# A change to a kernel

A Trainium2 kernel in Tile. Each change is traced through the code before it is run; then its result is given, and at the end why.

## The inputs

From the reference program:

~~~python
D_MODEL = 1024
BATCH = 1
SEQ = 1024
DEPTH = 1
DEC_BATCH = 1
DEC_SEQ = 1024
PAST_LEN = 128
D_CONV = D_MODEL
CONV_WIDTH = 3
GLA_HEADS = 4
GLA_DK = D_MODEL // 2
GLA_DV = D_MODEL
HEAD_K = GLA_DK // GLA_HEADS
HEAD_V = GLA_DV // GLA_HEADS
GATE_RANK = 16
GATE_TEMP = 16.0
CHUNK = 64
EPS = 1e-6
SPLIT_SIZES = (D_CONV, D_CONV, D_CONV, D_CONV,
               GLA_DK, GLA_DK, GLA_DV, GLA_DV,
               GATE_RANK, GATE_RANK,
               D_MODEL, D_MODEL)
N_IN = sum(SPLIT_SIZES)
kernel_name = 'hybrid_conv_gla_bidir_encoder'
_drawn_inputs = setup_inputs
def setup_inputs(seed: int = 0) -> dict:
    key = jax.random.key(seed)
    ks = jax.random.split(key, 24)
    f32 = jnp.float32
    nrm = lambda k, shape, s: jax.random.normal(k, shape, f32) * s
    return {
        'x_prompt': nrm(ks[0], (BATCH, SEQ, D_MODEL), 1.0),
        'x_sample': nrm(ks[1], (DEC_BATCH, DEC_SEQ, D_MODEL), 1.0),
        'c_prompt': nrm(ks[2], (BATCH, D_MODEL), 1.0),
        'c_sample': nrm(ks[3], (DEC_BATCH, D_MODEL), 1.0),
        'w_ada': nrm(ks[4], (DEPTH, D_MODEL, 3 * D_MODEL), 0.5 * D_MODEL ** -0.5),
        'b_ada': nrm(ks[5], (DEPTH, 3 * D_MODEL), 0.02),
        'norm_g': 1.0 + nrm(ks[6], (DEPTH, D_MODEL), 0.02),
        'w_in': nrm(ks[7], (DEPTH, D_MODEL, N_IN), D_MODEL ** -0.5),
        'conv_w': nrm(ks[8], (DEPTH, CONV_WIDTH, D_CONV), CONV_WIDTH ** -0.5),
        'conv_b': nrm(ks[9], (DEPTH, D_CONV), 0.02),
        'w_gate_f': nrm(ks[10], (DEPTH, GATE_RANK, GLA_DK), GATE_RANK ** -0.5),
        'b_gate_f': 1.0 + nrm(ks[11], (DEPTH, GLA_DK), 0.5),
        'w_gate_b': nrm(ks[12], (DEPTH, GATE_RANK, GLA_DK), GATE_RANK ** -0.5),
        'b_gate_b': 1.0 + nrm(ks[13], (DEPTH, GLA_DK), 0.5),
        'gla_norm_g': 1.0 + nrm(ks[14], (DEPTH, GLA_DV), 0.02),
        'w_a_out': nrm(ks[15], (DEPTH, D_CONV, D_MODEL), D_CONV ** -0.5),
        'w_b_out': nrm(ks[16], (DEPTH, GLA_DV, D_MODEL), GLA_DV ** -0.5),
        'w_out': nrm(ks[17], (DEPTH, D_MODEL, D_MODEL), D_MODEL ** -0.5),
        'final_norm_g': 1.0 + nrm(ks[18], (D_MODEL,), 0.02),
    }
def setup_inputs(seed=0):
    import zlib
    import numpy as np
    out = dict(_drawn_inputs(seed))
    spreads = {}
    factors = {'b_ada': 3.341,
     'norm_g': 7.175,
     'conv_b': 64.0,
     'w_gate_b': 28.408,
     'gla_norm_g': 64.0,
     'final_norm_g': 8.321,
     'w_gate_f': 8.0,
     'b_gate_f': 8.0,
     'b_gate_b': 8.0,
     'w_b_out': 2.79}
    for name, (base, spread) in spreads.items():
        noise = np.random.default_rng([zlib.crc32(name.encode()), seed]).standard_normal(out[name].shape)
        drawn = base * np.exp(spread * noise) if base else spread * noise
        out[name] = __import__('jax').numpy.asarray(drawn.astype(out[name].dtype))
    for name, factor in factors.items():
        out[name] = (out[name] * factor).astype(out[name].dtype)
    return out
~~~

## The kernel

This version passes the check below.

~~~python
from contextlib import ExitStack
from itertools import chain
import numpy as np
import concourse.bass as bass
import concourse.tile as tile
from concourse import mybir
from concourse.masks import make_identity
from concourse._compat import with_exitstack
F32 = mybir.dt.float32
F32R = mybir.dt.float32r
U8 = mybir.dt.uint8
AF = mybir.ActivationFunctionType
ALU = mybir.AluOpType
P = 128
D = 1024
KT = D // P
L = 1024
TB = L // P
HALF = 512
NH = 4
DV = 256
RANK = 16
EPS = 1e-6
LEVELS = (1, 2, 4, 8, 16, 32, 64)
MASKED = (1, 2, 4, 8, 16)
DEEP = 41.0
W_AB, W_AC, W_AX, W_AZ, W_Q, W_K, W_V, W_BZ, W_MA, W_MB, W_A, W_B, W_ADA, W_GATE = (
    0, 8, 16, 24, 32, 36, 40, 48, 56, 64, 72, 80, 88, 104)
NTILES = 112
NBIG, NSMALL, NW, NRAW = 10, 8, 2, 3
V_C, V_NG, V_CB, V_GG, V_CW, V_BF, V_BB, V_ADA = 0, 16, 24, 32, 40, 64, 68, 72
NVEC = 96
def sub_ap(t, off, dims):
    a = t[:, :] if len(t.shape) == 2 else t[:, :, :]
    return bass.AP(a.tensor, a.offset + off, [list(a.ap[0])] + [list(x) for x in dims])
@with_exitstack
def encoder_kernel(ctx, tc, x_p, x_s, x_t, weights, w_lr, w_gate, w_out, vectors, b_gate, final_norm_g, masks, y_p, y_s):
    nc = tc.nc
    xs = [x_p[0], x_s[0]]
    ys = [y_p[0], y_s[0]]
    w_out = w_out[0]
    const = ctx.enter_context(tc.tile_pool(name="const", bufs=1))
    sb = ctx.enter_context(tc.tile_pool(name="sb", bufs=1))
    psd = ctx.enter_context(tc.tile_pool(name="psd", bufs=4, space=bass.MemoryType.PSUM))
    psl = ctx.enter_context(tc.tile_pool(name="psl", bufs=2, space=bass.MemoryType.PSUM))
    psm = ctx.enter_context(tc.tile_pool(name="psm", bufs=2, space=bass.MemoryType.PSUM))
    dram = ctx.enter_context(tc.tile_pool(name="dram", bufs=1, space=bass.MemoryType.DRAM))
    def big(name, dtype=F32, shape=(P, 2, L)):
        return sb.tile(list(shape), dtype, name=name, tag="big", bufs=NBIG)
    def small(name, dtype=F32, shape=(P, L)):
        return sb.tile(list(shape), dtype, name=name, tag="small", bufs=NSMALL)
    def dense_ps():
        return psd.tile([P, HALF], F32, name="ps")
    def level_ps():
        return psl.tile([P, HALF], F32, name="pl")
    def misc_ps():
        return psm.tile([P, HALF], F32, name="pm")
    ident = const.tile([P, P], F32, name="ident")
    make_identity(nc, ident)
    vecs = const.tile([P, NVEC], F32, name="vecs")
    mod = const.tile([P, KT, 2, 2], F32, name="mod")
    s1 = const.tile([P, KT, 2], F32, name="s1")
    nbg = const.tile([P, 8], F32, name="nbg")
    consts = const.tile([P, 8], F32, name="consts")
    mhalf, eps = consts[:, :4], consts[:, 4:5]
    nc.vector.memset(mhalf, -0.5)
    nc.vector.memset(eps, EPS)
    ones = const.tile([P, P], F32R, name="ones")
    nc.vector.tensor_scalar(out=ones, in0=ident, scalar1=0.0, scalar2=1.0, op0=ALU.mult, op1=ALU.add)
    scs = const.tile([P, KT, 4], F32R, name="scs")
    sv = const.tile([5, 2, P], F32, name="sv")
    mk = const.tile([P, len(MASKED), P], U8, name="mk")
    hh = sb.tile([P, KT, L], F32R, name="hh")
    hl = sb.tile([P, KT, L], F32R, name="hl")
    ta_d = [dram.tile([KT, P, L], F32, name=f"ta_d{s}") for s in range(2)]
    ob_d = [dram.tile([KT, P, L], F32, name=f"ob_d{s}") for s in range(2)]
    mg_d = [dram.tile([P, KT, L], F32, name=f"mg_d{s}") for s in range(2)]
    r1_d = dram.tile([P, L], F32, name="r1_d")
    gb_d = dram.tile([2, P, D], F32, name="gb_d")
    def staged(src, shape=(P, L), queue=lambda load: None):
        raw = sb.tile(list(shape), F32, name="raw", tag="raw", bufs=NRAW)
        queue(nc.sync.dma_start(out=raw, in_=src))
        return raw
    def split(hi, lo, raw, engine):
        high = nc.scalar.copy(out=hi, in_=raw)
        engine.tensor_sub(out=lo, in0=raw, in1=hi.bitcast(F32))
        return high
    def load_w(i, shape=(KT, P), w=None, **kw):
        with tc.high_priority(offset=30):
            if w is None:
                w = sb.tile([P, 2, *shape], F32R, name="w", tag="w", bufs=NW)
            raw = staged(weights[i].rearrange("p (k c) -> p k c", c=shape[1]), (P, *shape), **kw)
            split(w[:, 0], w[:, 1], raw, nc.vector)
        return w[:, 0], w[:, 1]
    def product(out, terms, first=True, last=True):
        n = len(terms)
        for i, ((ahi, alo), (bhi, blo)) in enumerate(terms):
            nc.tensor.matmul(out, ahi, bhi, start=(first and i == 0), stop=False)
            nc.tensor.matmul(out, ahi, blo, start=False, stop=False)
            nc.tensor.matmul(out, alo, bhi, start=False, stop=(last and i == n - 1))
    def mm3(out, lhs, rhs, ks=range(KT), first=True, last=True):
        product(out, [(lhs(k), rhs(k)) for k in ks], first, last)
    def h_act(k, sl):
        return hh[:, k, sl], hl[:, k, sl]
    def halves(i, use, act=h_act, w=None):
        hi, lo = w or load_w(i)
        for t in range(2):
            sl = slice(t * HALF, (t + 1) * HALF)
            ps = dense_ps()
            for ks in (range(KT // 2), range(KT // 2, KT)):
                mm3(ps, lambda k: (hi[:, k, :], lo[:, k, :]), lambda k: act(k, sl), ks=ks,
                    first=(ks[0] == 0), last=(ks[0] > 0))
                if ks[0]:
                    use(ps, sl)
                yield
    def run(steps):
        for _ in steps:
            pass
    def rms_scale(ss, n, width, name):
        r = sb.tile([P, n], F32, name=name, bufs=2)
        nc.gpsimd.tensor_scalar(out=r, in0=ss, scalar1=1.0 / width, scalar2=EPS,
                                op0=ALU.mult, op1=ALU.add)
        nc.gpsimd.tensor_tensor(out=r, in0=r, in1=mhalf[:, :n], op=ALU.pow)
        return r
    def over_features(parts, out, first=True, last=True):
        for i, x in enumerate(parts):
            for t in range(2):
                nc.tensor.matmul(out(t), ones if x.dtype == F32R else ones.bitcast(F32), x[:, t * HALF:(t + 1) * HALF],
                                 start=(first and i == 0), stop=(last and i == len(parts) - 1))
    def token_scale(sums, out, tmp):
        for t in range(2):
            y, m = out[:, t * HALF:(t + 1) * HALF], tmp[:, t * HALF:(t + 1) * HALF]
            nc.scalar.activation(out=y, in_=sums[t], func=AF.Abs_reciprocal_sqrt, scale=1.0 / D, bias=eps)
            nc.scalar.activation(out=m, in_=y, func=AF.Square, scale=1.0 / 32.0)
            nc.vector.scalar_tensor_tensor(out=m, in0=sums[t], scalar=D * EPS, in1=m, op0=ALU.add, op1=ALU.mult)
            nc.vector.scalar_tensor_tensor(out=y, in0=m, scalar=3.0, in1=y, op0=ALU.subtract, op1=ALU.mult)
    def scale(s, f, x, r):
        nc.vector.scalar_tensor_tensor(out=x, in0=x, scalar=s1[:, f, s:s + 1], in1=r, op0=ALU.mult, op1=ALU.mult)
    def shift(s, f, x, sl):
        by = mod[:, f, 0, s:s + 1]
        nc.scalar.activation(out=hh[:, f, sl], in_=x, func=AF.Identity, bias=by)
        nc.vector.scalar_tensor_tensor(out=hl[:, f, sl], in0=x, scalar=by, in1=hh.bitcast(F32)[:, f, sl],
                                       op0=ALU.add, op1=ALU.subtract)
    order = []
    def after(later, sooner):
        tc.add_manual_dep(later.ins, sooner.ins.name, mybir.DependencyInfo(
            mybir.DependencyClass.NoSync, mybir.DependencyReason.DATA), reason="order")
    def queue(load):
        if order:
            after(load, order[-1])
        order.append(load)
    def ada(i, engines, queue=lambda load: None, silu=None):
        ps = misc_ps()
        for kg in range(2):
            raw = small("araw", shape=(P, 4, 2 * P))
            queue(nc.sync.dma_start(out=raw, in_=weights[i + kg].rearrange("p (k c) -> p k c", c=2 * P)))
            w = big("wa", F32R, (P, 2, 4, 2 * P))
            high = split(w[:, 0], w[:, 1], raw, engines[kg])
            if i + kg == W_ADA:
                after(high, silu)
            for k in range(4):
                for part in range(2):
                    nc.tensor.matmul(ps[:4, :2 * P], scs[:, 4 * kg + k, :], w[:, part, k, :],
                                     start=(kg + k + part == 0), stop=(kg * k * part == 3))
        return ps[:4, :2 * P], raw[:4, 0, :]
    def start():
        rows = small("rows", shape=(NVEC, P))
        queue(nc.sync.dma_start(out=rows, in_=vectors))
        vps = misc_ps()
        nc.tensor.transpose(out=vps[:, :NVEC], in_=rows, identity=ident[:NVEC, :NVEC])
        nc.vector.tensor_copy(out=vecs, in_=vps[:, :NVEC])
        nc.vector.tensor_scalar_mul(out=vecs[:, V_NG:V_NG + KT], in0=vecs[:, V_NG:V_NG + KT], scalar1=-0.5)
        nc.vector.tensor_scalar_mul(out=nbg, in0=vecs[:, V_BF:V_BF + 8], scalar1=-1.0 / 16.0)
        sc = sb.tile([P, 2, KT], F32, name="sc")
        silu = nc.scalar.activation(out=sc.rearrange("p s k -> p (s k)"), in_=vps[:, V_C:V_C + 16], func=AF.Sigmoid)
        nc.gpsimd.tensor_mul(out=sc.rearrange("p s k -> p (s k)"), in0=sc.rearrange("p s k -> p (s k)"),
                             in1=vecs[:, V_C:V_C + 16])
        sct = sc.rearrange("p s k -> p k s")
        nc.gpsimd.tensor_copy(out=scs[:, :, 0:2], in_=sct)
        nc.gpsimd.tensor_sub(out=scs[:, :, 2:4], in0=sct, in1=scs.bitcast(F32)[:, :, 0:2])
        sel = sb.tile([4, 2], F32, name="sel")
        nc.scalar.activation(out=consts[:, 5:6], in_=sc[:, 0, :1], func=AF.Abs_reciprocal_sqrt, bias=eps)
        nc.vector.tensor_add(out=sel, in0=ident[:4, 0:2], in1=ident[:4, 2:4])
        xT = [big("xT") for _ in range(KT // 2)]
        sums = [level_ps(), level_ps()]
        adds = []
        def tokens(i):
            sq = big("sq")
            for b in range(2):
                queue(nc.sync.dma_start(out=xT[i][:, b, :], in_=x_t[0, 2 * i + b]))
                nc.scalar.activation(out=sq[:, b, :], in_=xT[i][:, b, :], func=AF.Square)
            last = i == KT // 2 - 1
            if not last:
                adds.append(nc.vector.tensor_add(out=sq[:, 0, :], in0=sq[:, 0, :], in1=sq[:, 1, :]))
            over_features([sq[:, b, :] for b in range(1 + last)], lambda t: sums[t], i == 0, last)
        def feature(f):
            ps, mrow = ada(W_ADA + 2 * f, (nc.gpsimd if f == 1 else nc.vector, nc.gpsimd), queue, silu)
            yield
            if f == 0:
                after(nc.vector.tensor_copy(out=mrow, in_=ps), adds[-1])
            else:
                nc.scalar.copy(out=mrow, in_=ps)
            tp = misc_ps()
            for j in range(2):
                nc.tensor.matmul(tp[:, 2 * j:2 * j + 2], mrow[:, j * P:(j + 1) * P], sel, start=True, stop=True)
            nc.vector.tensor_tensor(out=mod[:, f], in0=tp[:, :4].rearrange("p (j s) -> p j s", s=2),
                                    in1=sub_ap(vecs, V_ADA + f, [[KT, 2], [0, 2]]), op=ALU.add)
            nc.vector.tensor_scalar(out=s1[:, f, :], in0=mod[:, f, 1, :], scalar1=1.0,
                                    scalar2=vecs[:, V_NG + f:V_NG + f + 1], op0=ALU.add, op1=ALU.mult)
            yield
        first = []
        def products(f, t):
            sl = slice(t * HALF, (t + 1) * HALF)
            for (hi, lo), ps in zip(first, banks):
                mm3(ps[t], lambda k: (hi[:, k, :], lo[:, k, :]), lambda k: h_act(k, sl), ks=[f],
                    first=(f == 0), last=(f == KT - 1))
        def weights_of(i):
            first.append(load_w((W_AC, W_AX, W_AZ)[i], w=big("wf", F32R, (P, 2, KT, P)) if i == 2 else None, queue=queue))
        features = chain(*[feature(f) for f in range(KT)])
        next(features)
        tokens(0)
        tokens(1)
        next(features)
        tokens(2)
        tokens(3)
        weights_of(0)
        rr = small("rr")
        token_scale(sums, rr, small("tmp"))
        weights_of(1)
        next(features)
        weights_of(2)
        banks = [[dense_ps(), dense_ps()], [dense_ps(), dense_ps()], [level_ps(), level_ps()]]
        def halves_of(f):
            for t in range(2):
                sl = slice(t * HALF, (t + 1) * HALF)
                x = xT[f // 2][:, f % 2, sl]
                scale(0, f, x, rr[:, sl])
                shift(0, f, x, sl)
                yield
        run(halves_of(0))
        next(features)
        for f in range(KT):
            ahead = halves_of(f + 1) if f + 1 < KT else iter(())
            for t in range(2):
                products(f, t)
                next(ahead, None)
                next(features, None)
        mf = small("mf", shape=(P, len(MASKED), P))
        nc.sync.dma_start(out=mf, in_=masks)
        nc.vector.tensor_copy(out=mk, in_=mf)
        return [[(b[t], slice(t * HALF, (t + 1) * HALF)) for t in range(2)] for b in banks]
    def gate_rows():
        grow = small("grow", shape=(5, D))
        for s in range(2):
            nc.vector.tensor_copy(out=sv[:, s, :], in_=ident[:5, s:s + 1].broadcast_to([5, P]))
            for i in (s + 2, 4):
                nc.vector.tensor_tensor(out=sv[:, s, :], in0=sv[:, s, :], in1=ident[:5, i:i + 1].broadcast_to([5, P]),
                                        op=ALU.add)
        for i in range(4):
            nc.vector.tensor_copy(out=grow[:4, i * 2 * P:(i + 1) * 2 * P], in_=ada(W_GATE + 2 * i, (nc.vector, nc.vector))[0])
            yield
        nc.sync.dma_start(out=grow[4:5, :], in_=b_gate)
        for s in range(2):
            gb = small("gb")
            for t in range(2):
                sl = slice(t * HALF, (t + 1) * HALF)
                gp = misc_ps()
                nc.tensor.matmul(gp, sv[:, s, :], grow[:, sl], start=True, stop=True)
                nc.vector.tensor_copy(out=gb[:, sl], in_=gp)
            nc.scalar.dma_start(out=gb_d[s], in_=gb)
            yield
    def prepare():
        acc = small("acc")
        for i in range(KT // 2):
            x = big("prep")
            nc.sync.dma_start(out=x, in_=x_t[1, 2 * i:2 * i + 2].rearrange("b p t -> p b t"))
            yield
            nc.scalar.activation(out=x, in_=x, func=AF.Square)
            if i == 0:
                nc.vector.tensor_add(out=acc, in0=x[:, 0, :], in1=x[:, 1, :])
            else:
                for b in range(2):
                    nc.vector.tensor_add(out=acc, in0=acc, in1=x[:, b, :])
            yield
        parts = big("sqp", F32R)
        split(parts[:, 0, :], parts[:, 1, :], acc, nc.vector)
        yield
        sums = [misc_ps(), misc_ps()]
        over_features((parts[:, 0, :], parts[:, 1, :]), lambda t: sums[t])
        token_scale(sums, acc, small("tmp"))
        nc.scalar.dma_start(out=r1_d, in_=acc)
        yield
    def refill(src, scaled):
        if scaled:
            rr = small("rr")
            nc.sync.dma_start(out=rr, in_=r1_d)
        for half in range(2):
            tiles = []
            for i in range(4 * half, 4 * half + 4, 2):
                raw = big("fill")
                nc.sync.dma_start(out=raw, in_=src[i:i + 2].rearrange("b p t -> p b t"))
                tiles += [(i + b, raw[:, b, :]) for b in range(2)]
            if scaled:
                for k, x in tiles:
                    scale(1, k, x, rr)
            if not half:
                yield
            for k, x in tiles:
                if scaled:
                    shift(1, k, x, slice(0, L))
                else:
                    split(hh[:, k, :], hl[:, k, :], x, nc.vector)
            yield
    def mixers(s, started):
        dense = chain(*[conv_tile(s, ct, started if ct == 0 else None) for ct in range(KT)])
        if started:
            for _ in range(10):
                next(dense)
        wgs = small("wgs", F32R, (96, 2, NH * P))
        lrs = small("lrs", F32R, (96, L))
        wraw = small("wraw", F32, (96, 2, NH * P))
        nc.sync.dma_start(out=wraw, in_=w_gate)
        whi = small("whi", F32R, (96, 2, NH * P))
        nc.vector.tensor_copy(out=whi, in_=wraw)
        nc.vector.tensor_copy(out=wgs[:64], in_=wraw[:64])
        nc.vector.tensor_sub(out=wgs[64:96], in0=wraw[64:96], in1=whi.bitcast(F32)[64:96])
        low_ranks(lrs)
        state = {}
        side = chain(prepare(), gate_rows()) if s == 0 else iter(())
        for h in range(NH):
            vals = values(state, h)
            next(vals)
            ahead = decays(state, h, wgs, lrs)
            for i, _ in enumerate(chain(queries(state, h), vals, gates_z(state, h))):
                if i % 3 == 0:
                    next(ahead, None)
                elif i % 6 == 1 and h:
                    next(side, None)
            run(ahead)
            for steps in attention(s, state, h):
                for _ in range(steps):
                    next(dense, None)
        run(dense)
        run(side)
    def low_ranks(lrs):
        raw = staged(w_lr, (P, KT, 2 * RANK))
        w = sb.tile([P, KT, 4 * RANK], F32R, name="wlr", tag="w", bufs=NW)
        split(w[:, :, :2 * RANK], w[:, :, 2 * RANK:], raw, nc.vector)
        lr = small("lr", shape=(2 * RANK, L))
        for t in range(2):
            sl = slice(t * HALF, (t + 1) * HALF)
            ps = dense_ps()
            for k in range(KT):
                for i, h in enumerate(h_act(k, sl)):
                    nc.tensor.matmul(ps[:4 * RANK], w[:, k, :], h, start=(k + i == 0), stop=(k * i == KT - 1))
            nc.scalar.copy(out=lr[:, sl], in_=ps[2 * RANK:4 * RANK])
            nc.vector.tensor_add(out=lr[:, sl], in0=ps[:2 * RANK], in1=lr[:, sl])
            nc.scalar.copy(out=lrs[:32, sl], in_=lr[:, sl])
            nc.vector.tensor_sub(out=lrs[32:64, sl], in0=lr[:, sl], in1=lrs.bitcast(F32)[:32, sl])
            nc.scalar.copy(out=lrs[64:96, sl], in_=lr[:, sl])
    def conv_tile(s, ct, started):
        pr, u, sg = small("pr"), small("u"), small("sg")
        w = [vecs[:, V_CW + 8 * i + ct:V_CW + 8 * i + ct + 1] for i in range(3)]
        def use_c(ps, sl):
            nc.scalar.copy(out=pr[:, sl], in_=ps)
        def use_x(ps, sl):
            nc.vector.tensor_mul(out=pr[:, sl], in0=ps, in1=pr[:, sl])
        def use_z(ps, sl):
            nc.scalar.activation(out=sg[:, sl], in_=ps, func=AF.Sigmoid)
            nc.vector.tensor_mul(out=sg[:, sl], in0=ps, in1=sg[:, sl])
            nc.gpsimd.tensor_mul(out=u[:, sl], in0=u[:, sl], in1=sg[:, sl])
        def use_b(ps, sl):
            nc.vector.tensor_mul(out=u[:, sl], in0=ps, in1=u[:, sl])
        def steps(n, wt, use):
            if started:
                for ps, sl in started[n]:
                    use(ps, sl)
                return iter(range(2))
            return halves(wt + ct, use)
        yield from steps(0, W_AC, use_c)
        yield from steps(1, W_AX, use_x)
        nc.vector.tensor_scalar(out=u, in0=pr, scalar1=w[1], scalar2=vecs[:, V_CB + ct:V_CB + ct + 1],
                                op0=ALU.mult, op1=ALU.add)
        for i, src, dst in ((0, slice(0, L - 1), slice(1, L)), (2, slice(1, L), slice(0, L - 1))):
            nc.vector.scalar_tensor_tensor(out=u[:, dst], in0=pr[:, src], scalar=w[i], in1=u[:, dst],
                                           op0=ALU.mult, op1=ALU.add)
        yield from steps(2, W_AZ, use_z)
        yield from halves(W_AB + ct, use_b)
        nc.scalar.dma_start(out=ta_d[s][ct], in_=u)
    def decays(state, h, wgs, lrs):
        t1, t2, t3 = big("t1"), big("t2"), big("t3")
        state["T", h] = t1
        for slot, d in ((1, 0), (0, 1)):
            i = 4 * d + h
            for t in range(2):
                sl = slice(t * HALF, (t + 1) * HALF)
                z = misc_ps()
                nc.tensor.matmul(z, wgs[:, d, h * P:(h + 1) * P], lrs[:, sl], start=True, stop=True)
                nc.scalar.activation(out=t1[:, slot, sl], in_=z, func=AF.Abs, bias=vecs[:, V_BF + i:V_BF + i + 1])
                nc.scalar.activation(out=t2[:, slot, sl], in_=z, func=AF.Relu, scale=-1.0 / 16.0, bias=nbg[:, i:i + 1])
            yield
        nc.scalar.activation(out=t1, in_=t1, func=AF.Exp, scale=-1.0)
        nc.scalar.activation(out=t1, in_=t1, func=AF.Ln, bias=1.0)
        nc.vector.scalar_tensor_tensor(out=t2, in0=t1, scalar=1.0 / 16.0, in1=t2, op0=ALU.mult, op1=ALU.add)
        yield
        nc.scalar.activation(out=t1, in_=t2, func=AF.Exp, scale=-1.0)
        nc.vector.tensor_scalar_max(out=t3, in0=t1, scalar1=float(np.exp(-DEEP)))
        nc.scalar.activation(out=t3, in_=t3, func=AF.Ln)
        yield
        nc.vector.scalar_tensor_tensor(out=t3, in0=t2, scalar=DEEP, in1=t3, op0=ALU.min, op1=ALU.add)
        nc.vector.scalar_tensor_tensor(out=t1, in0=t3, scalar=1.0, in1=t1,
                                       op0=ALU.subtract, op1=ALU.mult, reverse0=True)
        yield
    def queries(state, h):
        qk = state["qk", h] = big("qk")
        yield from halves(W_Q + h, lambda ps, sl: nc.scalar.mul(out=qk[:, 0, sl], in_=ps, mul=float(P) ** -0.5))
        yield from halves(W_K + h, lambda ps, sl: nc.scalar.copy(out=qk[:, 1, sl], in_=ps))
    def values(state, h):
        V = state["V", h] = big("Vh", F32R, (P, TB, DV)), big("Vl", F32R, (P, TB, DV))
        w = [load_w(W_V + 2 * h + kg, (4, DV), big("wv", F32R, (P, 2, 4, DV))) for kg in range(2)]
        yield
        for g in range(TB // 2):
            ps = psd.tile([P, 2, DV], F32, name="ps")
            for b in range(2):
                ts = slice((2 * g + b) * P, (2 * g + b + 1) * P)
                mm3(ps[:, b, :], lambda k: h_act(k, ts), lambda k: (w[k // 4][0][:, k % 4, :], w[k // 4][1][:, k % 4, :]))
                if b:
                    gs = slice(2 * g, 2 * g + 2)
                    split(V[0][:, gs, :], V[1][:, gs, :], ps, nc.vector)
                yield
    def gates_z(state, h):
        sz = state["sz", h] = big("sz")
        def use(j):
            def silu(ps, sl):
                nc.scalar.activation(out=sz[:, j, sl], in_=ps, func=AF.Sigmoid)
                nc.vector.tensor_mul(out=sz[:, j, sl], in0=ps, in1=sz[:, j, sl])
            return silu
        for j in range(2):
            yield from halves(W_BZ + 2 * h + j, use(j))
    def attention(s, state, h):
        T, qk = state["T", h], state["qk", h]
        qs, kr = qk[:, 0, :], qk[:, 1, :]
        Q, K = big("Q"), big("K")
        AT = small("AT", shape=(P, TB, P))
        nc.vector.tensor_mul(out=Q, in0=T, in1=qs.unsqueeze(1).broadcast_to([P, 2, L]))
        def level_products(km, qm):
            for g in range(2):
                pl = level_ps()
                for j in range(4):
                    c = 4 * g + j
                    nc.tensor.matmul(pl[:, j * P:(j + 1) * P], km[:, c * P:(c + 1) * P], qm(c), start=True, stop=True)
                yield slice(4 * g, 4 * g + 4), pl.rearrange("p (c t) -> p c t", t=P)
        nc.vector.tensor_mul(out=K[:, 0, :], in0=qs, in1=kr)
        for b in range(2):
            nc.vector.tensor_mul(out=sub_ap(K, L + b, [[2, HALF]]), in0=sub_ap(Q, b * (L + 1), [[2, HALF]]),
                                 in1=sub_ap(qk, L + 1 - b, [[2, HALF]]))
        X = big("Xh", F32R), big("Xl", F32R)
        split(*X, K, nc.vector)
        nc.scalar.copy(out=K[:, 0, :], in_=kr)
        nc.vector.tensor_copy(out=K[:, 1, :], in_=kr)
        yield 2
        def own_products(j):
            pls = [level_ps(), level_ps()]
            over_features([x[:, j, :] for x in X], lambda t: pls[t])
            for g in range(2):
                yield slice(4 * g, 4 * g + 4), pls[g].rearrange("p (c t) -> p c t", t=P)
        for cs, pl in own_products(0):
            nc.scalar.copy(out=AT[:, cs, :], in_=pl)
        for i, B in enumerate(LEVELS):
            n = L // (2 * B)
            if B == 1:
                products = own_products(1)
            else:
                km = small("km")
                nc.scalar.copy(out=sub_ap(km, 0, [[2 * B, n], [B, 2], [1, B]]),
                               in_=sub_ap(K, 0, [[2 * B, n], [L + B, 2], [1, B]]))
                products = level_products(km, lambda c: sub_ap(Q, c * P, [[2 * B, P // (2 * B)], [L + B, 2], [1, B]]))
            for cs, pl in products:
                if B in MASKED:
                    nc.vector.copy_predicated(out=AT[:, cs, :], mask=mk[:, i:i + 1, :].broadcast_to([P, 4, P]), data=pl)
                else:
                    for a in range(0, P, 2 * B):
                        lo_, hi_ = slice(a, a + B), slice(a + B, a + 2 * B)
                        nc.scalar.copy(out=AT[lo_, cs, hi_], in_=pl[lo_, :, hi_])
                        nc.scalar.copy(out=AT[hi_, cs, lo_], in_=pl[hi_, :, lo_])
            qv = sub_ap(Q, 0, [[L + B, 2], [2 * B, n], [1, B]])
            nc.vector.tensor_tensor(out=qv, in0=qv, in1=sub_ap(T, B, [[L - B, 2], [2 * B, n], [0, B]]), op=ALU.mult)
            for off_k, off_t in ((0, L + B), (L + B, 0)):
                kv = sub_ap(K, off_k, [[2 * B, n], [1, B]])
                nc.vector.tensor_tensor(out=kv, in0=kv, in1=sub_ap(T, off_t, [[2 * B, n], [0, B]]), op=ALU.mult)
            tv = sub_ap(T, 0, [[L, 2], [2 * B, n]])
            nc.vector.tensor_tensor(out=tv, in0=tv, in1=sub_ap(T, B, [[L, 2], [2 * B, n]]), op=ALU.mult)
            yield 2
        V, sz = state["V", h], state["sz", h]
        Td = sb.tile([P, 2, TB], F32, name="Td", bufs=2)
        nc.vector.tensor_copy(out=Td, in_=sub_ap(T, 0, [[L, 2], [P, TB]]))
        Qs = big("Qh", F32R), big("Ql", F32R)
        split(Qs[0], Qs[1], Q, nc.gpsimd)
        As = big("As", F32R, (P, 2, TB, P))
        split(As[:, 0], As[:, 1], AT, nc.vector)
        chunks = {0: (0, 1, 2, 3, 4, 5, 6), 1: (7, 6, 5, 4, 3, 2, 1)}
        kts = {}
        for d in (1, 0):
            kts[d] = big("kt", F32R, (P, 2, TB, P))
            for j0 in (0, 4):
                part = chunks[d][j0:j0 + 4]
                m = len(part)
                tp = misc_ps()
                for j, c in enumerate(part):
                    nc.tensor.transpose(out=tp[:, j * P:(j + 1) * P], in_=K[:, d, c * P:(c + 1) * P], identity=ident)
                split(kts[d][:, 0, j0:j0 + m, :], kts[d][:, 1, j0:j0 + m, :],
                      tp[:, :m * P].rearrange("p (j t) -> p j t", t=P), nc.vector)
            yield 1
        st = small("st", shape=(P, 4, DV))
        def states(d, out):
            prev = None
            for j0 in range(0, TB - 1, 2):
                ps = misc_ps()
                pair = chunks[d][j0:j0 + 2]
                for j, c in enumerate(pair):
                    product(ps[:, j * DV:(j + 1) * DV],
                            [((kts[d][:, 0, j0 + j, :], kts[d][:, 1, j0 + j, :]), (V[0][:, c, :], V[1][:, c, :]))])
                for j, c in enumerate(pair):
                    new = st[:, 2 * d + (j0 + j) % 2, :]
                    kv = ps[:, j * DV:(j + 1) * DV]
                    if prev is None:
                        nc.vector.tensor_copy(out=new, in_=kv)
                    else:
                        nc.vector.scalar_tensor_tensor(out=new, in0=prev, scalar=Td[:, 1 - d, c:c + 1], in1=kv,
                                                       op0=ALU.mult, op1=ALU.add)
                    prev = new
                    hi, lo = out(c + 1 - 2 * d)
                    split(hi, lo, new, nc.vector)
                yield
        SB = big("SBh", F32R, (P, TB, DV)), big("SBl", F32R, (P, TB, DV))
        for _ in states(1, lambda c: (SB[0][:, c, :], SB[1][:, c, :])):
            yield 1
        SF = big("SF", F32R, (P, 4, 2, DV))
        forward = states(0, lambda c: (SF[:, c % 4, 0, :], SF[:, c % 4, 1, :]))
        for c in range(TB):
            if c % 2 == 0:
                next(forward, None)
                yield 1
            if c % 4 == 0:
                ot = small("ot", shape=(P, 4, DV))
                ss = sb.tile([P, 4], F32, name="oss", bufs=2)
            b = c % 4
            cs = slice(c * P, (c + 1) * P)
            o = misc_ps()[:, :DV]
            terms = [((As[:, 0, c, :], As[:, 1, c, :]), (V[0][:, c, :], V[1][:, c, :]))]
            if c < TB - 1:
                terms.append(((Qs[0][:, 0, cs], Qs[1][:, 0, cs]), (SB[0][:, c, :], SB[1][:, c, :])))
            if c > 0:
                terms.append(((Qs[0][:, 1, cs], Qs[1][:, 1, cs]), (SF[:, c % 4, 0, :], SF[:, c % 4, 1, :])))
            product(o, terms)
            nc.scalar.activation(out=ot[:, b, :], in_=o, func=AF.Square, accum_out=ss[:, b:b + 1])
            nc.scalar.copy(out=ot[:, b, :], in_=o)
            if b != 3:
                continue
            yield 1
            r = rms_scale(ss, 4, DV, "ors")
            nc.vector.tensor_tensor(out=ot, in0=ot, in1=r.unsqueeze(2).broadcast_to([P, 4, DV]), op=ALU.mult)
            yield 1
            half = c // 4
            sl = slice(half * HALF, (half + 1) * HALF)
            for j in range(2):
                i = 2 * h + j
                tp = misc_ps()
                for b in range(4):
                    nc.tensor.transpose(out=tp[:, b * P:(b + 1) * P], in_=ot[:, b, j * P:(j + 1) * P], identity=ident)
                nc.vector.scalar_tensor_tensor(out=sz[:, j, sl], in0=tp, scalar=vecs[:, V_GG + i:V_GG + i + 1],
                                               in1=sz[:, j, sl], op0=ALU.mult, op1=ALU.mult)
                if half:
                    nc.scalar.dma_start(out=ob_d[s][i], in_=sz[:, j, :])
    def merge(s, src, scaled):
        def reload(src):
            tiles = []
            for k in range(KT):
                b = big("b", F32R)
                split(b[:, 0, :], b[:, 1, :], staged(src[k]), nc.vector)
                tiles.append(b)
            return lambda k, sl: (tiles[k][:, 0, sl], tiles[k][:, 1, sl])
        def gate(i):
            sg = small("sg")
            run(halves(W_MA + i, lambda ps, sl: nc.scalar.activation(out=sg[:, sl], in_=ps, func=AF.Sigmoid)))
            return sg
        gates = [gate(0), gate(1)]
        w = load_w(W_A)
        act = reload(ta_d[s])
        m1 = []
        for f in range(KT):
            if f < 4:
                if f % 2 == 0:
                    pair = big("m1")
                m1.append(pair[:, f % 2, :])
            else:
                m1.append(small("m1"))
            run(halves(W_A + f, lambda ps, sl: nc.vector.tensor_mul(out=m1[f][:, sl], in0=ps, in1=gates[f][:, sl]),
                       act, w if f == 0 else None))
            gates.append(gate(f + 2))
        w = load_w(W_B)
        act = reload(ob_d[s])
        for f in range(KT):
            g = gates[KT + f]
            def use(ps, sl):
                nc.vector.tensor_mul(out=g[:, sl], in0=ps, in1=g[:, sl])
                nc.gpsimd.tensor_add(out=g[:, sl], in0=m1[f][:, sl], in1=g[:, sl])
            run(halves(W_B + f, use, act, w))
            w = None
            nc.scalar.dma_start(out=mg_d[s][:, f, :], in_=g)
            if f + 2 < KT:
                gates.append(gate(KT + f + 2))
            if f == KT - 5:
                fill = refill(src, scaled)
            if f in (KT - 5, KT - 3, KT - 2):
                w = load_w(W_B + f + 1)
                next(fill)
    def final():
        fg = small("fg")
        nc.sync.dma_start(out=fg, in_=final_norm_g.unsqueeze(0).broadcast_to([P, D]))
        gb = [small("gb") for _ in range(2)]
        for s in range(2):
            nc.sync.dma_start(out=gb[s], in_=gb_d[s])
        for s in range(2):
            for tb in range(TB):
                ts = slice(tb * P, (tb + 1) * P)
                mg = big("mg", F32R, (P, 2, KT, P))
                split(mg[:, 0], mg[:, 1], staged(mg_d[s][:, :, ts], (P, KT, P)), nc.gpsimd)
                xy = big("xy")
                xt, y = xy[:, 0, :], xy[:, 1, :]
                nc.sync.dma_start(out=xt, in_=xs[s][ts, :])
                edges = (0, HALF, 3 * D // 4, D) if (s, tb) == (1, TB - 1) else (0, HALF, D)
                ss = sb.tile([P, 4], F32, name="ss", bufs=2)
                for i, (lo, hi) in enumerate(zip(edges, edges[1:])):
                    sl = slice(lo, hi)
                    ps = dense_ps()[:, :hi - lo]
                    mm3(ps, lambda k: (mg[:, 0, k, :], mg[:, 1, k, :]), lambda k: h_act(k, sl))
                    nc.vector.tensor_mul(out=y[:, sl], in0=ps, in1=gb[s][:, sl])
                    nc.vector.tensor_add(out=y[:, sl], in0=y[:, sl], in1=xt[:, sl])
                    nc.scalar.activation(out=xt[:, sl], in_=y[:, sl], func=AF.Square, scale=float(D) ** -0.5,
                                         accum_out=ss[:, i:i + 1])
                    if i:
                        nc.gpsimd.tensor_scalar(out=ss[:, i:i + 1], in0=ss[:, i:i + 1], scalar1=ss[:, i - 1:i],
                                                scalar2=EPS if hi == D else 0.0, op0=ALU.add, op1=ALU.add)
                r = sb.tile([P, 1], F32, name="rs", bufs=2)
                nc.gpsimd.tensor_tensor(out=r, in0=ss[:, i:i + 1], in1=mhalf[:, :1], op=ALU.pow)
                for t, queue in enumerate((nc.sync, nc.scalar)):
                    sl = slice(t * HALF, (t + 1) * HALF)
                    nc.vector.scalar_tensor_tensor(out=y[:, sl], in0=y[:, sl], scalar=r, in1=fg[:, sl],
                                                   op0=ALU.mult, op1=ALU.mult)
                    queue.dma_start(out=ys[s][ts, sl], in_=y[:, sl])
    started = start()
    mixers(0, started)
    merge(0, x_t[1], True)
    mixers(1, None)
    merge(1, w_out.rearrange("(k p) c -> k p c", p=P), False)
    final()
_OUTS = [((1, L, D), "float32"), ((1, L, D), "float32")]
def _masks():
    i = np.arange(P)
    out = np.zeros((P, len(MASKED), P), np.float32)
    for n, b in enumerate(MASKED):
        blk = i // b
        out[:, n, :] = (blk[:, None] // 2 == blk[None, :] // 2) & (blk[:, None] != blk[None, :])
    return out
def _layout(x_prompt, x_sample, c_prompt, c_sample, w_ada, b_ada, norm_g, w_in, conv_w, conv_b, w_gate_f, b_gate_f,
            w_gate_b, b_gate_b, gla_norm_g, w_a_out, w_b_out, w_out, final_norm_g):
    w_in, w_ada = w_in[0], w_ada[0]
    def tiles(w, k=KT):
        nk, nc = D // (k * P), w.shape[1] * k // D
        return w.reshape(nk, k, P, nc, D // k).transpose(3, 0, 2, 1, 4).reshape(nk * nc, P, D)
    cols = np.split(w_in, np.cumsum([D, D, D, D, D // 2, D // 2, D, D, 2 * RANK, D])[:], axis=1)
    a_b, a_c, a_x, a_z, q, k, v, b_z, lr, m_a, m_b = cols
    shift, scale, gate = np.split(w_ada, 3, axis=1)
    mods = np.stack([shift.reshape(D, KT, P), scale.reshape(D, KT, P)], axis=2).reshape(D, 2 * D)
    weights = np.concatenate([tiles(a_b), tiles(a_c), tiles(a_x), tiles(a_z), tiles(q), tiles(k), tiles(v, 4),
                              tiles(b_z), tiles(m_a), tiles(m_b), tiles(w_a_out[0]), tiles(w_b_out[0]),
                              tiles(mods, 4), tiles(gate, 4)])
    assert weights.shape == (NTILES, P, D)
    w_gate = np.zeros((96, 2, NH * P), w_in.dtype)
    for g in range(3):
        w_gate[32 * g:32 * g + RANK, 0] = w_gate_f[0]
        w_gate[32 * g + RANK:32 * g + 2 * RANK, 1] = w_gate_b[0]
    vectors = np.concatenate([a.reshape(-1, P) for a in (
        c_prompt, c_sample, norm_g, conv_b, gla_norm_g, conv_w, b_gate_f, b_gate_b, b_ada)])
    x_t = np.stack([x_prompt[0].T, x_sample[0].T]).reshape(2, KT, P, L)
    return {"x_p": x_prompt, "x_s": x_sample, "x_t": x_t, "weights": weights,
            "w_lr": lr.reshape(KT, P, 2 * RANK).transpose(1, 0, 2), "w_gate": w_gate, "w_out": w_out,
            "vectors": vectors, "b_gate": b_ada[:, 2 * D:], "final_norm_g": final_norm_g, "masks": _masks()}
def kernel(**inputs):
    import concourse.bacc as _bacc
    from concourse.bass_utils import run_bass_kernel_spmd as _run
    nc = _bacc.Bacc("TRN2", target_bir_lowering=False, num_devices=1)
    arrays, args = {}, []
    for name, a in _layout(**inputs).items():
        a = np.ascontiguousarray(a)
        arrays[f"in_{name}_dram"] = a
        args.append(nc.dram_tensor(f"in_{name}_dram", a.shape, mybir.dt.from_np(a.dtype), kind="ExternalInput").ap())
    for i, (shape, dtype) in enumerate(_OUTS):
        dt = mybir.dt.from_np(np.dtype(dtype))
        args.append(nc.dram_tensor(f"out_{i}_dram", shape, dt, kind="ExternalOutput").ap())
    with tile.TileContext(nc) as tc:
        encoder_kernel(tc, *args)
    r = _run(nc, [arrays], core_ids=[0])
    return tuple(r.results[0][f"out_{i}_dram"] for i in range(len(_OUTS)))
~~~

## The check

Each version is built for the chip and then run in the instruction-level simulator with its race detector on. The run must end, and the outputs must be finite and agree with the reference within bounds. A version can fail by a data race, a semaphore race, a deadlock, NaN or inf, wrong values, a read of memory that it has not written, or a refusal by the build. The simulator fills memory that was never written with NaN and refuses most reads of bytes that still belong to an earlier tile. Tile gives a tile its slot at its first write; tiles of one tag take their slots in the order in which the code first writes them, while other ready work may be reordered; a deadlock over slots is found when the kernel is built.

## Change 1, to the kernel above

~~~diff
--- before.py
+++ after.py
@@ -68,7 +68,7 @@
     ones = const.tile([P, P], F32R, name="ones")
     nc.vector.tensor_scalar(out=ones, in0=ident, scalar1=0.0, scalar2=1.0, op0=ALU.mult, op1=ALU.add)
     scs = const.tile([P, KT, 4], F32R, name="scs")
-    sv = const.tile([5, 2, P], F32, name="sv")
+    sc = const.tile([P, 2, KT], F32, name="sc")
     mk = const.tile([P, len(MASKED), P], U8, name="mk")
     hh = sb.tile([P, KT, L], F32R, name="hh")
     hl = sb.tile([P, KT, L], F32R, name="hl")
@@ -171,7 +171,6 @@
         nc.vector.tensor_copy(out=vecs, in_=vps[:, :NVEC])
         nc.vector.tensor_scalar_mul(out=vecs[:, V_NG:V_NG + KT], in0=vecs[:, V_NG:V_NG + KT], scalar1=-0.5)
         nc.vector.tensor_scalar_mul(out=nbg, in0=vecs[:, V_BF:V_BF + 8], scalar1=-1.0 / 16.0)
-        sc = sb.tile([P, 2, KT], F32, name="sc")
         silu = nc.scalar.activation(out=sc.rearrange("p s k -> p (s k)"), in_=vps[:, V_C:V_C + 16], func=AF.Sigmoid)
         nc.gpsimd.tensor_mul(out=sc.rearrange("p s k -> p (s k)"), in0=sc.rearrange("p s k -> p (s k)"),
                              in1=vecs[:, V_C:V_C + 16])
@@ -250,24 +249,28 @@
         nc.vector.tensor_copy(out=mk, in_=mf)
         return [[(b[t], slice(t * HALF, (t + 1) * HALF)) for t in range(2)] for b in banks]
     def gate_rows():
-        grow = small("grow", shape=(5, D))
-        for s in range(2):
-            nc.vector.tensor_copy(out=sv[:, s, :], in_=ident[:5, s:s + 1].broadcast_to([5, P]))
-            for i in (s + 2, 4):
-                nc.vector.tensor_tensor(out=sv[:, s, :], in0=sv[:, s, :], in1=ident[:5, i:i + 1].broadcast_to([5, P]),
-                                        op=ALU.add)
-        for i in range(4):
-            nc.vector.tensor_copy(out=grow[:4, i * 2 * P:(i + 1) * 2 * P], in_=ada(W_GATE + 2 * i, (nc.vector, nc.vector))[0])
+        acc = big("gacc")
+        for k in range(KT):
+            raw = staged(weights[W_GATE + k])
+            for seq, engine in enumerate((nc.vector, nc.vector)):
+                out, by = acc[:, seq, :], sc[:, seq, k:k + 1]
+                if k == 0:
+                    engine.tensor_scalar_mul(out=out, in0=raw, scalar1=by)
+                else:
+                    engine.scalar_tensor_tensor(out=out, in0=raw, scalar=by, in1=out, op0=ALU.mult, op1=ALU.add)
             yield
-        nc.sync.dma_start(out=grow[4:5, :], in_=b_gate)
-        for s in range(2):
-            gb = small("gb")
+        bias = small("bias")
+        nc.sync.dma_start(out=bias, in_=b_gate.broadcast_to([P, D]))
+        parts = big("gh", F32R), big("gl", F32R)
+        split(*parts, acc, nc.vector)
+        yield
+        for seq in range(2):
+            sums = [misc_ps(), misc_ps()]
+            over_features([x[:, seq, :] for x in parts], lambda t: sums[t])
             for t in range(2):
                 sl = slice(t * HALF, (t + 1) * HALF)
-                gp = misc_ps()
-                nc.tensor.matmul(gp, sv[:, s, :], grow[:, sl], start=True, stop=True)
-                nc.vector.tensor_copy(out=gb[:, sl], in_=gp)
-            nc.scalar.dma_start(out=gb_d[s], in_=gb)
+                nc.vector.tensor_add(out=acc[:, seq, sl], in0=sums[t], in1=bias[:, sl])
+            nc.scalar.dma_start(out=gb_d[seq], in_=acc[:, seq, :])
             yield
     def prepare():
         acc = small("acc")
@@ -334,7 +337,7 @@
             for i, _ in enumerate(chain(queries(state, h), vals, gates_z(state, h))):
                 if i % 3 == 0:
                     next(ahead, None)
-                elif i % 6 == 1 and h:
+                elif i % 3 == 1 and h:
                     next(side, None)
             run(ahead)
             for steps in attention(s, state, h):
@@ -629,7 +632,8 @@
                 xy = big("xy")
                 xt, y = xy[:, 0, :], xy[:, 1, :]
                 nc.sync.dma_start(out=xt, in_=xs[s][ts, :])
-                edges = (0, HALF, 3 * D // 4, D) if (s, tb) == (1, TB - 1) else (0, HALF, D)
+                last = (s, tb) == (1, TB - 1)
+                edges = (0, HALF, 3 * D // 4, D) if last else (0, HALF, D)
                 ss = sb.tile([P, 4], F32, name="ss", bufs=2)
                 for i, (lo, hi) in enumerate(zip(edges, edges[1:])):
                     sl = slice(lo, hi)
@@ -644,8 +648,8 @@
                                                 scalar2=EPS if hi == D else 0.0, op0=ALU.add, op1=ALU.add)
                 r = sb.tile([P, 1], F32, name="rs", bufs=2)
                 nc.gpsimd.tensor_tensor(out=r, in0=ss[:, i:i + 1], in1=mhalf[:, :1], op=ALU.pow)
-                for t, queue in enumerate((nc.sync, nc.scalar)):
-                    sl = slice(t * HALF, (t + 1) * HALF)
+                for lo, hi, queue in zip(edges, edges[1:], (nc.sync, nc.scalar, nc.sync)) if last else ((0, D, nc.sync),):
+                    sl = slice(lo, hi)
                     nc.vector.scalar_tensor_tensor(out=y[:, sl], in0=y[:, sl], scalar=r, in1=fg[:, sl],
                                                    op0=ALU.mult, op1=ALU.mult)
                     queue.dma_start(out=ys[s][ts, sl], in_=y[:, sl])
@@ -675,7 +679,7 @@
     mods = np.stack([shift.reshape(D, KT, P), scale.reshape(D, KT, P)], axis=2).reshape(D, 2 * D)
     weights = np.concatenate([tiles(a_b), tiles(a_c), tiles(a_x), tiles(a_z), tiles(q), tiles(k), tiles(v, 4),
                               tiles(b_z), tiles(m_a), tiles(m_b), tiles(w_a_out[0]), tiles(w_b_out[0]),
-                              tiles(mods, 4), tiles(gate, 4)])
+                              tiles(mods, 4), gate.reshape(KT, P, D)])
     assert weights.shape == (NTILES, P, D)
     w_gate = np.zeros((96, 2, NH * P), w_in.dtype)
     for g in range(3):
~~~

### Trace

**Step 1. Inventory of the hunks.**
- `sv` (const, 1024 B a partition) is dropped. `sc` becomes a const tile `[P, 2, KT]` F32, 64 B.
- The local `sc` allocation in `start` is removed.
- `gate_rows` is rewritten. It uses tag "big" for `gacc`, `gh`, `gl`; tag "raw" through `staged`; tag "small" for `bias`; and `misc_ps` banks. It now yields 8 + 1 + 2 times.
- `mixers` pulls `side` at `i % 3 == 1` instead of `i % 6 == 1`.
- `final` scales and stores a whole row of 1024 on `nc.sync`, except for the last block, which uses three pieces.
- `_layout` stores the gate weights as `gate.reshape(KT, P, D)`.

**Step 2. `sc` under its new scope.** Is it written before `gate_rows` reads it? `start` no longer assigns the name, so it resolves to the const tile. The Sigmoid activation and the `nc.gpsimd.tensor_mul` fill all 16 columns. `gate_rows` runs from `mixers`, after `start()`, and Tile orders the reads after those writes. Column `V_C + 8*seq + k` of `vecs` holds feature `k*128 + p` of sequence `seq`, so `sc[:, seq, k:k + 1]` is that feature's silu. This closes.

**Step 3. Gate values and layout.** `weights[W_GATE + k]` is `gate` rows k*128 to k*128+127, for indices 104 to 111. The tile count stays at 8, so `assert weights.shape == (NTILES, P, D)` holds. For k = 0 the accumulator is overwritten; for k = 1 to 7 it is added to, element for element in place. The `ones` product sums over the partitions and leaves the sum on all 128, and the bias is added after that. `b_gate` has shape (1, 1024), so `broadcast_to([P, D])` is the same form that `fg` gets after its `unsqueeze(0)`. The arithmetic agrees with silu(c) @ gate + b.

**Step 4. Operands and PSUM in `gate_rows`.** `gh` and `gl` are F32R, so `over_features` picks the F32R `ones`. Each `sums[t]` is `[P, 512]` F32, one 2 KiB bank, and two of the `psm` pool's two slots are used. The `tensor_add` has one PSUM input and one SBUF input, within the limit of one PSUM tensor input for VectorE that the Trainium skill states on its PSUM page. Its overwrite of `acc` comes after `split` has read it, an ordering that Tile keeps. No fault here.

**Step 5. How far `side` advances per head.** The enumerated chain gives 8 steps from `queries` (two `halves` of 4), 8 from `vals` after its first `next`, and 8 from `gates_z`: i = 0 to 23. With `i % 3 == 1` the pulls fall at 1, 4, 7, 10, 13, 16, 19, 22, which is eight per head for h = 1, 2, 3. `prepare` yields 2 × 4 + 1 + 1 = 10 times.
- h = 1: eight pulls, ending after the square and adds of the fourth `prep` tile.
- h = 2: pull 1 is the `sqp` split and pull 2 the token scale. Pulls 3 to 8 enter `gate_rows` and do k = 0 to 5.
- h = 3: k = 6, 7, then the split into `gh`, `gl`, then the two sequences.

So `gacc` is first written during head 2's dense phase, and its last accesses come in head 3. It stays live across `attention(0, state, 2)`. Does that attention leave a "big" slot for it? NBIG is 10.

**Step 6. Big slots in head 2 before the states.** After the dense phase the live ones are T (`t1`), `qk`, `Vh`, `Vl`, `sz`, 5 in all, since `t2`, `t3` and both `wv` have had their last reads. `Q` and `K` make 7, and `Xh`, `Xl` make 9, with `qk` still needed by the copies of `kr`. With `gacc` that is 10, which just fits. After the levels, `X`, `qk` and, after the `Td` copy, T are gone. `Qh`, `Ql` and `As` are added and Q goes: V 2, `sz` 1, Qs 2, `As` 1, K 1 = 7. The two `kt` tiles make 9, and 10 with `gacc`. Still no shortage.

**Step 7. Big slots at `SB`.** K's last read is the `nc.tensor.transpose` for d = 0, so K frees. Live at the first `split` in `states(1, ...)`: `Vh`, `Vl`, `sz`, `Qh`, `Ql`, `As`, `kts[1]`, `kts[0]` = 8. Without `gacc`, `SBh` and `SBl` bring it to exactly 10. With `gacc` it is 9, `SBh` takes the tenth slot, and `SBl` needs an eleventh.

**Step 8. Can any holder be released before `SBl` is first written?**
- `Vh`, `Vl`, `Qh`, `Ql` and `As` feed the output `product(o, terms)`, whose terms for c < 7 read both `SB` tiles. They wait on `SBl`.
- `sz` waits for the normalised output, also later.
- `kts[0]` is read by `forward`, whose own `split` needs `SF`, a later "big" tile behind `SBl`.
- `kts[1]` needs all four pairs of `states(1)`. The first `lo` subtraction is the stalled write. The state for j = 2 overwrites `st[:, 2, :]`, which that subtraction still reads. So pair 1's `misc_ps` bank stays held, and pair 3 cannot get a bank behind pairs 1 and 2. `kts[1]` is not released.
- `SBh` is read with `SBl`.

**Step 9. Can `gacc` finish early instead?** Its steps k = 6 and 7 need only `raw` tiles and `sc`, so they might be scheduled ahead. Its next reader is `split(*parts, acc, nc.vector)`, which first writes `gh` and `gl`. Both carry tag "big" and stand in head 3's code, behind `SBl` and behind some of head 3's own tiles. Tiles of one tag are first written in code order, so `gh` cannot go before `SBl`, and `gacc` cannot be released. The wait is a cycle: `SBl` waits for a slot, and every holder waits for `SBl` or for something behind it.

**Step 10. The old pacing, as a test of the count.** Before, four pulls per head left no `side` big tile open at an attention: each `prep` tile is opened and closed in two pulls, and `ada` uses its `wa` tiles within one pull. So the passing code peaks at exactly 10 at `SB`, consistent with NBIG = 10.

**Step 11. `final`.** For ordinary blocks one multiply over `slice(0, D)` and one store on `nc.sync` cover the row. For the last block the three edges zip with three queues and cover 0 to 1024. `[P, 1]` scalar `r` and `fg` are unchanged. Nothing wrong there.

**Step 12. Weighing.** Values, operands, layout and stores hold up. The slot count does not: eleven "big" tiles must be live at once in head 2's attention, on every schedule, with ten slots. The forecast is a deadlock over slots, found while the kernel is built, before any value is computed.

Verdict before the run: it deadlocks (chance of passing: 4 in 100).

### Result

The version deadlocked.

~~~text
DeadlockException: Deadlock detected!
Tile SBl_4445 (needed by I-4455, InstTensorTensor from kernel.py::86) is waiting for a slot of tag 'big' of pool 'sb' (bufs=10); all of that tag's slots are held by As_4381, Qh_4377, Ql_4378, SBh_4444, Vh_3466, Vl_3467, gacc_3634, kt_4384, kt_4416, sz_3856.
Tile pm_4533 (needed by I-4534, InstMatmult from kernel.py::98) is waiting for a slot of tag 'pm' (without tag= or offset=, a tile's tag is its name) of pool 'psm' (bufs=2); all of that tag's slots are held by pm_4472, pm_4498.
Tile ps_4975 (needed by I-4976, InstMatmult from kernel.py::98) is waiting for a slot of tag 'ps' (without tag= or offset=, a tile's tag is its name) of pool 'psd' (bufs=4); all of that tag's slots are held by ps_4801, ps_4865, ps_4906, ps_4945.
Tile raw_5298 (needed by I-5299, InstDMACopy from kernel.py::82) is waiting for a slot of tag 'raw' (without tag= or offset=, a tile's tag is its name) of pool 'sb' (bufs=3); all of that tag's slots are held by raw_4850, raw_4855, raw_5239.
Tile w_5238 (needed by I-5241, InstTensorCopy from kernel.py::85) is waiting for a slot of tag 'w' (without tag= or offset=, a tile's tag is its name) of pool 'sb' (bufs=2); all of that tag's slots are held by w_4796, w_4940.
If the tiles on a line above must be live at the same time, raise bufs= for their tag or give some of them another tag.
  line 706, in kernel: with tile.TileContext(nc) as tc:
~~~

## Trying a fix

Steps 7 to 9 found this fault: SBl_4445 waits for tag 'big' (bufs=10), and gacc_3634 is among the ten holders. gate_rows must open and close gacc within one head's dense phase. Moving it wholly into head 3 keeps the new computation and needs no SBUF.

~~~diff
--- before.py
+++ after.py
@@ -330,9 +330,11 @@
         low_ranks(lrs)
         state = {}
-        side = chain(prepare(), gate_rows()) if s == 0 else iter(())
+        side, rows = (prepare(), gate_rows()) if s == 0 else (iter(()), iter(()))
         for h in range(NH):
             vals = values(state, h)
             next(vals)
             ahead = decays(state, h, wgs, lrs)
+            if h == NH - 1:
+                side = chain(side, rows)
             for i, _ in enumerate(chain(queries(state, h), vals, gates_z(state, h))):
                 if i % 3 == 0:
@@ -341,4 +343,6 @@
                     next(side, None)
             run(ahead)
+            if h == NH - 1:
+                run(side)
             for steps in attention(s, state, h):
                 for _ in range(steps):
~~~

prepare ends at head 2's second pull. Head 3's eight pulls accumulate k = 0 to 7, and run(side) finishes before its attention. Dense-phase holders peak at nine: two wv, t1, t2, t3, qk, Vh, Vl, gacc, with sz coming only after wv is read. With gh and gl the count is eight. SBl again has its tenth slot. The remaining risk is a hidden fault in the small or raw order, or in values never yet simulated; both look sound. Chance of passing: 88 in 100.

The patched version passed the check.

The run confirms that no slot deadlock is left and the outputs agree; the patched version was not run on a chip. The patch cures the fault. It gives up `gate_rows` work during head 2 and runs the last three steps together in head 3. The cause's "must open and close gacc within one head's dense phase" is too strong: the closing `run(side)`, after head 3's `attention`, would also do.

## Why change 1 failed

The rule comes from the text of the check and the code: tag `big` has `NBIG` = 10 slots, and its tiles are first written in code order, so a tile whose last reader must first write a later tile of the tag cannot be freed early. The passing kernel's four pulls a head left no `side` tile of tag `big` open at an `attention`.

On a chip. The build stops while the instructions are being ordered, so no program exists and nothing reaches a chip.

The trace in hindsight. Step 7 decided it, resting on step 5's pull count; steps 8 and 9 closed the cycle. The eleven tiles, the pulls at i = 1 to 22 and the yields of ten and eleven all recount correctly. The message bears out step 8's claim about `misc_ps`: `pm_4472` and `pm_4498` are held and `pm_4533` waits, which fits its pairs counted from 0.

One slip, without effect: step 11 says "the three edges zip with three queues". `edges` holds four values there, 0, 512, 768 and 1024, which make three spans.

No step rested on left-out lines. The trace named no second fault, and no run showed one. The patched version leaves the layout, the gate arithmetic and `final` as change 1 wrote them, and it passes the check.

To carry over. When a generator interleaved with other work is rewritten or paced anew, find which yield it stands at when a slot-hungry section begins, and add any tile it still holds to that section's peak for the tag. Then check whether that tile's last reader writes a later tile of the same tag, or waits, directly or through other work, for one.
